# A change to a kernel

A Trainium2 kernel in raw Bass. Each change is traced through the code before it is run; then its result is given, and at the end why.

## The inputs

From the reference program:

~~~python
D_MODEL = 1024
BATCH = 1
SEQ = 256
DEPTH = 1
CHUNK = 64
GMLP_BLOCK = 128
GMLP_GROUPS = 4
GMLP_WIDTH = D_MODEL
GMLP_GROUP_DIM = GMLP_WIDTH // GMLP_GROUPS
SB_HEADS = 16
SB_HEAD_DIM = 64
SB_WIDTH = SB_HEADS * SB_HEAD_DIM
SB_QBLOCK = 128
D_FF = 2816
N_BRANCHES = 2
D_IN = 2 * GMLP_WIDTH + 3 * SB_WIDTH + N_BRANCHES * D_MODEL
EPS = 1e-6
DEPTH_2 = 2
N_HEADS = 16
HEAD_DIM = D_MODEL // N_HEADS
D_FF_2 = 4 * D_MODEL
N_A_LAYERS = DEPTH_2 // 2
N_B_LAYERS = DEPTH_2 - N_A_LAYERS
MOBA_BLOCK = 256
MOBA_TOPK = 3
MOBA_Q_CHUNK = 16
FOX_Q_BLOCK = 128
RMS_EPS = 1e-6
NEG_INF = -1e30
_drawn_inputs = setup_inputs
def setup_inputs(seed=0):
    out = dict(first_inputs(seed))
    for name, value in second_inputs(seed + 1).items():
        if name != "x":
            out[name + "_2"] = value
    return out
def setup_inputs(seed=0):
    import zlib
    import numpy as np
    out = dict(_drawn_inputs(seed))
    spreads = {}
    factors = {'b_gate': 5.164,
     'gmlp_ln_g': 4.17,
     'gmlp_ln_b': 3.738,
     'ff2_norm': 2.975,
     'attn_norm_2': 8.0,
     'kv_norm_2': 8.0,
     'mlp_norm_2': 3.553,
     'final_norm_2': 2.854}
    for name, (base, spread) in spreads.items():
        noise = np.random.default_rng([zlib.crc32(name.encode()), seed]).standard_normal(out[name].shape)
        drawn = base * np.exp(spread * noise) if base else spread * noise
        out[name] = __import__('jax').numpy.asarray(drawn.astype(out[name].dtype))
    for name, factor in factors.items():
        out[name] = (out[name] * factor).astype(out[name].dtype)
    return out
~~~

## The kernel

This version passes the check below. Parts that the changes do not touch are left out, as marked.

~~~python
from contextlib import ExitStack
import numpy as np
import concourse.bass as bass
from concourse import mybir
from concourse.alu_op_type import AluOpType as ALU
ACT = mybir.ActivationFunctionType
F32 = mybir.dt.float32
F32R = mybir.dt.float32r
BF16 = mybir.dt.bfloat16
I32 = mybir.dt.int32
AX_X = mybir.AxisListType.X
ds = bass.ds
# ... lines 13 to 16 left out
S = TOK * P
# ... lines 18 to 47 left out
def att_sems(extra):
    return {"diag_done": 1, "rbc_ready": 1, "rbc_done": 1, "vall_done": 4, "v_done": PAIRS, "qt_done": PAIRS,
            "kt_done": PAIRS, "z_ready": HEADS, "r_ready": HEADS, "w_done": HEADS, "y_ready": PAIRS,
# ... lines 51 to 55 left out
PHASES = [
    ("turn_ff1", TR(1, 8)), ("stat_ff1", STAT), ("ff1", ff_sems(N_FF)),
    ("turn_mix", TR(1, 8)), ("stat_mix", ROOT), ("stick", att_sems(STICK)),
# ... lines 59 to 83 left out
def unit_shapes():
    shapes = []
    for name, adds in PHASES:
# ... lines 87 to 91 left out
        elif name in ("stick", "moba", "fox"):
# ... lines 93 to 104 left out
def two_blocks(nc, x_in, ff1_norm, ff1_w_gate, ff1_w_up, ff1_w_down, mix_norm, w_in, b_gate, gmlp_ln_g,
# ... lines 106 to 109 left out
    with ctx:
# ... lines 111 to 177 left out
        c_dram = nc.dram_tensor("c_dram", [HEADS, S], F32, kind="Internal").ap()
        bank = [ctx.enter_context(nc.psum_tensor(f"bank{n}", [P, 512], F32)) for n in range(8)]
        up_bank, t_bank = bank[4:8], bank[6:8]
        q_bank, k_bank, rbc_bank = bank[0], bank[1], bank[4]
        def y_bank(phase, pr):
            return bank[4] if phase == "stick" and pr == PAIRS - 1 else bank[3]
        landed = [sem(f"landed{n}") for n in range(RAW)]
        s = {name: sem(name) for name in (
# ... lines 186 to 191 left out
            "abs_done", "exp_done", "ln_done", "sp_done", "spm_done", "sp_hi", "sp_lo", "w_done", "wm_done",
# ... lines 193 to 230 left out
        def _(sp):
# ... lines 232 to 304 left out
            def att_units(phase, q_w, k_w, v_w):
# ... lines 306 to 318 left out
                for pr in range(1, PAIRS):
                    pair(b + RING + 2 * pr, pr)
                    if phase == "stick":
# ... lines 322 to 349 left out
            att_units("stick", *qkv_stick)
# ... lines 351 to 367 left out
        def _(pool):
# ... lines 369 to 418 left out
            def pair(phase, pr, e, old):
# ... lines 420 to 427 left out
                if phase != "stick":
# ... lines 429 to 435 left out
            def weights(pr):
                for h in range(2):
                    pool.wait_ge(s["w_done"], 2 * pr + h + 1)
                    pool.sem_inc(s["pool_turns"], 1)
                    causal(work[2], h).then_inc(s["wm_done"], 1)
            def pairs(phase):
                if phase == "fox":
                    pool.wait_ge(s["cn_done"], 1)
                if phase != "stick":
# ... lines 445 to 448 left out
                for i in range(1, PAIRS // 2):
                    for e in range(2):
                        if phase != "stick":
                            biases(phase, 2 * i + e)
                        pair(phase, 2 * i + e, e, True)
                if phase == "stick":
                    weights(PAIRS - 1)
            pairs("stick")
# ... lines 457 to 482 left out
        def _(act):
# ... lines 484 to 560 left out
            def attention(phase, soft, turn_b, stats):
                b = at(phase, "units")
                hp = at(phase, "z_ready")
# ... lines 564 to 569 left out
                def first_part(pr, e):
                    for h in range(2):
# ... lines 572 to 578 left out
                        else:
                            act.wait_ge(s["z_ready"], hp + 2 * pr + h + 1)
# ... lines 581 to 591 left out
                def second_part(pr, e):
                    if pr:
                        act.wait_ge(s["y_ready"], at(phase, "y_ready") + pr)
                    for h in range(2):
                        act.wait_ge(s["r_ready"], hp + 2 * pr + h + 1)
                        src = t_bank[h] if soft else bank[4 + 2 * e + h]
                        act.activation(work[2][:, h, 0:3 * P], src[:, 0:3 * P], ACT.Copy if soft else ACT.Exp)\
                            .then_inc(s["w_done"], 1)
                def y_part(pr):
                    act.wait_ge(s["y_ready"], at(phase, "y_ready") + pr + 1)
                    act.activation(yt_hi[:, ds(pr, 1), :], y_bank(phase, pr)[:, 0:S], ACT.Copy).then_inc(s["y_hi"], 1)
                def cycle(c, pr, e):
                    if soft:
                        second_part(pr, e)
                        if pr:
                            y_part(pr - 1)
                        first_part(pr + 1, 1 - e)
                        hi(c + 2)
                    else:
# ... lines 611 to 613 left out
                        if pr:
                            y_part(pr - 1)
# ... lines 616 to 655 left out
                if soft:
                    y_part(PAIRS - 3)
# ... lines 658 to 661 left out
                    y_part(PAIRS - 2)
                    second_part(PAIRS - 1, 1)
                    hi(b + 28)
                    y_part(PAIRS - 1)
                else:
                    first_part(PAIRS - 1, 1)
                    y_part(PAIRS - 3)
# ... lines 669 to 671 left out
                    y_part(PAIRS - 2)
                    hi(b + 28)
                    second_part(PAIRS - 1, 1)
                    y_part(PAIRS - 1)
# ... lines 676 to 724 left out
            attention("stick", False, lambda: turned("turn_mix", 1, [(xt_hi, 1)]),
# ... lines 726 to 790 left out
        def _(dve):
            def lo(c, i=0):
                c, i = c + RING * i, 0
                if c >= UNITS:
                    return
                w = UNIT[c][0]
                dve.wait_ge(s["hi_ready"], c + 1 + RING * i)
                dve.tensor_tensor(w_lo[:, c % RING, 0:w], raw[:, c % RAW, 0:w],
                                  w_hi[:, c % RING, 0:w].bitcast(F32), ALU.subtract).then_inc(s["lo_ready"], 1)
# ... lines 800 to 878 left out
                for tok in range(TOK):
                    ins = dve.tensor_scalar(diag[:, tok, :], ident[:], rstd[:, tok:tok + 1], None, ALU.mult)
                ins.then_inc(s["diag_done"], 1)
            def squared_root(phase):
                root(phase)
                dve.wait_ge(s["rstd_done"], at(phase, "rstd_done") + 2)
                dve.tensor_tensor(rstd_sq[:], rstd[:], rstd[:], ALU.mult).then_inc(s["rsq_done"], 1)
            def add_half(phase, scale, half, last_unit):
                consumed(dve, last_unit)
                first = 2 * half if phase in ("ff1", "ff2", "mlp0", "mlp1") else 4 * half
                for tok in range(TOK):
                    v = x[:, tok, half * 512:(half + 1) * 512]
                    by = rstd_sq[:, tok:tok + 1] if scale is None else scale
                    dve.scalar_tensor_tensor(v, bank[first + tok][:], by, v, ALU.mult, ALU.add)\
                        .then_inc(s["x_done"], 1)
            def ffn_end(phase, scale, between):
                b = at(phase, "units") + dict(PHASES)[phase]["units"]
                add_half(phase, scale, 0, b - 3)
                lo(b + 2)
                between()
                add_half(phase, scale, 1, b - 1)
                lo(b + 3)
            def attention(phase, kind, turn_b, stats):
                b = at(phase, "units")
                hp = at(phase, "z_ready")
                own = at(phase, "abs_done" if kind == "stick" else "sm_done")
                def q_evac(c, e, src=q_bank):
                    consumed(dve, c)
                    dve.scalar_tensor_tensor(qt[:, e, :], src[:, 0:S], float(DH) ** -0.5, rbc[:],
                                             ALU.mult, ALU.mult).then_inc(s["qt_done"], 1)
                def k_evac(c, e, src=k_bank):
                    consumed(dve, c + 1)
                    dve.tensor_tensor(kt[:, e, :], src[:, 0:S], rbc[:], ALU.mult).then_inc(s["kt_done"], 1)
                def first_part(pr):
                    if kind == "stick":
                        return
                    for h in range(2):
                        dve.wait_ge(s["z_ready"], hp + 2 * pr + h + 1)
                        dve.wait_ge(s["bias_done"], at(phase, "bias_done") + 2 * pr + h + 1)
                        a, z, c = work[0][:, h, :], bank[4 + h], bias[:, pr % 2, h, :]
                        dve.tensor_tensor_reduce(a[:, 0:P], z[:, 0:P], c[:, 0:P], -1.0, FAR, ALU.add, ALU.min,
                                                 mx[:, h, 0:1])
                        dve.tensor_tensor_reduce(a[:, P:3 * P], z[:, P:3 * P], c[:, P:3 * P], -1.0, FAR, ALU.add,
                                                 ALU.min, mx[:, h, 1:2]).then_inc(s["sm_done"], 1)
                def second_part(pr):
                    e = pr % 2
                    for h in range(2):
                        if kind == "stick":
                            dve.wait_ge(s["ln_done"], own + 2 * pr + h + 1)
                            dve.scalar_tensor_tensor(work[1][:, h, 0:3 * P], bank[4 + 2 * e + h][:, 0:3 * P], 0.0,
                                                     work[0][:, h, 0:3 * P], ALU.max, ALU.add)\
                                .then_inc(s["sp_done"], 1)
                        else:
                            dve.wait_ge(s["p_done"], own + 2 * pr + h + 1)
                            dve.reciprocal(rinv[:, h, :], rsum[:, h, :]).then_inc(s["rs_done"], 1)
                            dve.wait_ge(s["rs_done"], own + 2 * pr + h + 1)
                            for t, cols in ((0, slice(0, P)), (1, slice(P, 3 * P))):
                                v = work[1][:, h, cols]
                                ins = dve.tensor_scalar(v, v, rinv[:, h, t:t + 1], None, ALU.mult)
                            ins.then_inc(s["pn_done"], 1)
                def halves(pr):
                    if kind != "stick":
                        return
                    for h in range(2):
                        n = 2 * pr + h + 1
                        if pr:
                            dve.wait_ge(s["r_ready"], hp + 2 * pr)
                        dve.wait_ge(s["spm_done"], at(phase, "spm_done") + n)
                        dve.tensor_copy(sp_hi[:, h, :], work[1][:, h, 0:3 * P]).then_inc(s["sp_hi"], 1)
                        dve.wait_ge(s["sp_hi"], at(phase, "sp_hi") + n)
                        dve.tensor_tensor(sp_lo[:, h, :], work[1][:, h, 0:3 * P], sp_hi[:, h, :].bitcast(F32),
                                          ALU.subtract).then_inc(s["sp_lo"], 1)
                def y_part(pr):
                    dve.wait_ge(s["y_hi"], at(phase, "y_hi") + pr + 1)
                    dve.tensor_tensor(yt_lo[:, ds(pr, 1), :], y_bank(phase, pr)[:, 0:S],
                                      yt_hi[:, ds(pr, 1), :].bitcast(F32), ALU.subtract).then_inc(s["y_lo"], 1)
                def cycle(c, pr, e):
                    first_part(pr + 1)
                    if kind != "stick" and pr:
                        y_part(pr - 1)
# ... lines 959 to 968 stand in the diff
                lo(b + 5)
                stats()
                if phase == "moba":
                    dve.wait_ge(s["rprod_done"], 1)
                diagonal(phase)
                lo(b + 6)
                if kind == "fox":
                    dve.wait_ge(s["rbc_done"], at(phase, "rbc_done") + 1)
                    dve.wait_ge(s["f_ready"], 1)
                    dve.tensor_tensor(fz, bank[5][0:HEADS, 0:S], rbc[0:HEADS, :], ALU.mult).then_inc(s["fz_done"], 1)
                    dve.wait_ge(s["fz_done"], 1)
                    dve.tensor_scalar(fm, fz, bf[:], 0.0, ALU.add, ALU.min).then_inc(s["fm_done"], 1)
                    dve.wait_ge(s["fm_done"], 1)
                    dve.wait_ge(s["fln_done"], 1)
                    dve.tensor_tensor(logft, fm, fe, ALU.subtract).then_inc(s["logft_done"], 1)
                    lo(b + 7)
                    q_evac(b + 4, 0, bank[2])
                    dve.wait_ge(s["lt_ready"], 1)
                    dve.tensor_copy(flat(logf[:]), bank[5][:, S:S + TOK * HEADS]).then_inc(s["logf_done"], 1)
                    lo(b + 8)
                    dve.wait_ge(s["c_ready"], 1)
                    dve.tensor_copy(ct[:], bank[5][0:HEADS, 0:S]).then_inc(s["ct_done"], 1)
                    dve.tensor_copy(flat(cn[:]), bank[5][:, S + TOK * HEADS:S + 2 * TOK * HEADS])\
                        .then_inc(s["cn_done"], 1)
                    k_evac(b + 4, 0, bank[3])
                    for u in (9, 10, 11):
                        lo(b + u)
                else:
                    lo(b + 7)
                    lo(b + 8)
                    dve.wait_ge(s["rbc_done"], at(phase, "rbc_done") + 1)
                    q_evac(b + 4, 0, bank[2])
                    k_evac(b + 4, 0, bank[3])
                    lo(b + 9)
                first_part(0)
                if kind != "fox":
                    lo(b + 10)
                second_part(0)
                if kind != "fox":
                    lo(b + 11)
                if kind != "fox":
                    lo(b + 12)
                halves(0)
                q_evac(b + 10, 1)
                if kind == "fox":
                    lo(b + 12)
                k_evac(b + 10, 1)
                lo(b + 13)
                for pr in range(PAIRS - 2):
                    cycle(b + 12 + 2 * pr, pr, pr % 2)
                first_part(PAIRS - 1)
                if kind == "stick":
                    second_part(PAIRS - 1)
                    y_part(PAIRS - 3)
                    halves(PAIRS - 1)
                    lo(b + 26)
                    lo(b + 27)
                    y_part(PAIRS - 2)
                    lo(b + 28)
                else:
                    y_part(PAIRS - 3)
                    second_part(PAIRS - 1)
                    lo(b + 26)
                    y_part(PAIRS - 2)
                    lo(b + 27)
                    lo(b + 28)
                y_part(PAIRS - 1)
            def chunks(phase, evac=None):
                b, n = at(phase, "units"), dict(PHASES)[phase]["units"] // RING
                def body(b, i, m0):
                    for e in range(2):
                        for j in range(1 if phase == "a_in" and e == m0 == 0 else 0, 4):
                            lo(b + 4 * e + AHEAD + j, i)
                        if evac:
                            evac(m0 + e, e, b + 4 * e + 3, i)
                if n > 1:
                    for i in range(0, n - 1):
                        body(b, i, 2 * i)
                body(b + RING * (n - 1), 0, 2 * (n - 1))
            def gate_bias(m, e, c, i):
# ... lines 1049 to 1104 left out
            attention("stick", "stick", lambda: turned("turn_mix", 1, [(xt_lo, xt_hi, 1)]),
# ... lines 1106 to 1228 left out
        def _(pe):
# ... lines 1230 to 1319 left out
                                    ins.then_inc(s["up_done"], 1)
                        ins.then_inc(s["used"], 1)
                def last_down(c, m):
                    def unit(j, toks):
                        half = j // 2
                        w = slot(c + j, 2, 1024)
                        for tok in toks:
                            for k in range(2):
                                row = (j % 2) * 2 + k
                                ins = three(bank[2 * half + tok][:], part(h_buffers(m), row, tok_cols(tok)),
                                            [v[:, k, :] for v in w], False, row == 3)
                        return ins
                    for j in range(2):
                        ready(c + j)
                        if j == 0:
                            pe.wait_ge(s["ht_lo"], at(phase, "ht_lo") + parts * (m + 1))
                        unit(j, range(TOK)).then_inc(s["used"], 1)
                    ready(c + 2)
                    unit(2, (0,))
                    ready(c + 3)
                    unit(3, (0,)).then_inc(s["tail_ready"], 1)
                    unit(2, (1,)).then_inc(s["used"], 1)
                    unit(3, (1,)).then_inc(s["used"], 1)
                def down(c, m, last):
                    for j in range(4):
                        if last and j == 3:
                            end()
                        ready(c + j)
                        if j == 0:
                            pe.wait_ge(s["ht_lo"], at(phase, "ht_lo") + parts * (m + 1))
                        half, n_k = j // 2, tiles_in // 2
                        w = slot(c + j, n_k, n_k * 512)
                        for k in range(n_k):
                            row = (j % 2) * n_k + k
                            for tok in range(TOK):
                                ins = three(bank[2 * half + tok][:], part(h_buffers(m), row, tok_cols(tok)),
                                            [v[:, k, :] for v in w], m == 0 and row == 0,
                                            last and row == tiles_in - 1)
                        ins.then_inc(s["used"], 1)
                up(b, 0, stationary(turn_phase), {1: start, 3: third})
                if gated:
                    token_rows(phase)
                for m in range(n - 1):
                    if m == 0:
                        opening()
                    up(b + RING * m + 4, m + 1)
                    if m == 0:
                        pe.wait_ge(s["g_done"], at(phase, "g_done") + 4)
                    down(b + RING * m + 8, m, False)
                if phase == "mlp1":
                    last_down(b + RING * n - 4, n - 1)
                else:
                    down(b + RING * n - 4, n - 1, True)
            def attention(phase, kind, turn_phase, turn_b, fill):
                b = at(phase, "units")
                hp = at(phase, "z_ready")
                sets = 2 if kind == "fox" else 1
                xq = (xq_hi, xq_lo) if kind == "fox" else (xt_hi, xt_lo)
                xkv = (xt_hi, xt_lo)
                def z_bank(e, h):
                    return bank[4 + 2 * e + h] if kind == "stick" else bank[4 + h]
                def project(c, n, half, banks=(q_bank, k_bank)):
                    if half == 0:
                        ready(c + n)
                    dst, src = banks[n], (xq, xkv)[n]
                    w = slot(c + n, 8, 1024)
                    for k in range(4 * half, 4 * half + 4):
                        ins = three(dst[:, 0:S], [v[:, k, :] for v in w], part(src, k, slice(0, S)),
                                    k == 0, k == KT - 1)
                    if half:
                        ins.then_inc(s["used"], 1)
                def project_pair(c):
                    for n in range(2):
                        for half in range(2):
                            project(c, n, half)
                def scores(pr, e):
                    pe.wait_ge(s["qt_done"], at(phase, "qt_done") + pr + 1)
                    pe.wait_ge(s["kt_done"], at(phase, "kt_done") + pr + 1)
                    qk = []
                    for h in range(2):
# ... lines 1400 to 1405 stand in the diff
                            pe.matmul(z[:, S:3 * P], k[:, P:S], q[:, P:S], start=False, stop=True,
                                      skip_group_check=True).then_inc(s["z_ready"], 1)
                        return
                    for q, k, z in qk:
                        pe.matmul(z[:, 0:P], q[:, 0:P], k[:, 0:P], start=True, stop=True)
                    for h, (q, k, z) in enumerate(qk):
                        ins = pe.matmul(z[:, P:3 * P], q[:, P:S], k[:, 0:S], start=False,
                                        stop=True, skip_group_check=True)
                        ins.then_inc(s["z_ready"], 1)
                def middle(pr, e):
                    if kind != "stick" and pr:
                        pe.wait_ge(s["w_done"], hp + 2 * pr)
                    for h in range(2):
                        if kind == "stick":
                            pe.wait_ge(s["sp_lo"], at(phase, "sp_lo") + 2 * pr + h + 1)
                            z = z_bank(e, h)
                            for sp in (sp_hi, sp_lo):
                                pe.matmul(z[:, 0:3 * P], ntri_r[:], sp[:, h, :], start=False, stop=True,
                                          skip_group_check=True)
                            for sp in (sp_hi, sp_lo):
                                ins = pe.matmul(z[:, P:S], nones_r[:], sp[:, h, S:3 * P], start=False, stop=True,
                                                skip_group_check=True)
                        else:
                            pe.wait_ge(s["pn_done"], at(phase, "pn_done") + 2 * pr + h + 1)
                            for o in range(3):
                                ins = pe.transpose(t_bank[h][:, o * P:(o + 1) * P],
                                                   work[1][:, h, o * P:(o + 1) * P], ident[:])
                        ins.then_inc(s["r_ready"], 1)
                def weighted(pr, e):
                    pe.wait_ge(s["v_done"], at(phase, "v_done") + pr + 1)
                    if kind == "stick":
                        pe.wait_ge(s["wm_done"], at(phase, "wm_done") + 2 * pr + 2)
                    else:
                        pe.wait_ge(s["w_done"], hp + 2 * pr + 2)
                    if pr:
                        pe.wait_ge(s["y_lo"], at(phase, "y_lo") + pr)
                    y = y_bank(phase, pr)
                    for h in range(2):
                        rows = slice(h * DH, (h + 1) * DH)
                        pe.matmul(y[rows, 0:S], vn[:, e, 0, rows], work[2][:, h, 0:S],
                                  start=True, stop=False)
                    for h in range(2):
                        rows = slice(h * DH, (h + 1) * DH)
                        ins = pe.matmul(y[rows, P:S], vn[:, e, 1, rows], work[2][:, h, S:3 * P],
                                        start=False, stop=True)
                    ins.then_inc(s["y_ready"], 1)
                def cycle(c, pr, e):
                    middle(pr, e)
                    if kind == "stick":
                        scores(pr + 1, 1 - e)
                    if pr:
                        weighted(pr - 1, 1 - e)
                    if kind != "stick":
                        scores(pr + 1, 1 - e)
                    project_pair(c)
                rows_times(b, 0, bank[0:2], xkv, first_wait=stationary(turn_phase, sets), hooks={1: turn_b})
                def gate_rows():
                    pe.wait_ge(s["wf_lo_done"], 1)
                    for k in range(KT):
                        ins = three(bank[5][0:HEADS, 0:S], [v[:, k, :] for v in (wf_hi, wf_lo)],
                                    part(xkv, k, slice(0, S)), k == 0, k == KT - 1)
                    ins.then_inc(s["f_ready"], 1)
                def gate_turns():
                    pe.wait_ge(s["logft_done"], 1)
                    for tok in range(TOK):
                        o = S + tok * HEADS
                        ins = pe.transpose(bank[5][:, o:o + HEADS], logft[:, tok * P:(tok + 1) * P],
                                           ident[0:HEADS, 0:HEADS])
                    ins.then_inc(s["lt_ready"], 1)
                def gate_sums():
                    pe.wait_ge(s["logf_done"], 1)
                    l0, l1, ctp, cnp = logf[:, 0, :], logf[:, 1, :], bank[5], bank[5][:, S + TOK * HEADS:512]
                    pe.matmul(ctp[0:HEADS, 0:P], l0, tri[:], start=True, stop=True)
                    pe.matmul(ctp[0:HEADS, P:S], l0, ones[:], start=True, stop=False)
                    pe.matmul(ctp[0:HEADS, P:S], l1, tri[:], start=False, stop=True)
                    pe.matmul(cnp[:, 0:HEADS], tri[:], l0, start=True, stop=True)
                    pe.matmul(cnp[:, HEADS:2 * HEADS], ones[:], l0, start=True, stop=False)
                    pe.matmul(cnp[:, HEADS:2 * HEADS], tri[:], l1, start=False, stop=True)\
                        .then_inc(s["c_ready"], 1)
                def first_pair(n):
                    for half in range(2):
                        project(b + 4, n, half, (bank[2], bank[3]))
                def first_scores():
                    if kind == "fox":
                        pe.wait_ge(s["cn_done"], 1)
                    scores(0, 0)
                if kind == "fox":
# ... lines 1493 to 1510 left out
                if kind == "stick":
# ... lines 1512 to 1583 left out
            attention("stick", "stick", "turn_mix", lambda: turn_x("turn_mix", 1, "ff1"), gelu_in)
# ... lines 1585 to 1635 left out
def kernel(**inputs):
# ... lines 1637 to 1640 left out
    for name in _INS:
        a = np.ascontiguousarray(inputs[name])
        arrays[f"in_{name}"] = a
        args.append(nc.dram_tensor(f"in_{name}", a.shape, mybir.dt.from_np(a.dtype), kind="ExternalInput").ap())
    args.append(nc.dram_tensor("out_x", (1, S, D), F32, kind="ExternalOutput").ap())
    two_blocks(nc, *args)
    return _run(nc, [arrays], core_ids=[0]).results[0]["out_x"]
~~~

## The check

Each version is built for the chip and then run in the instruction-level simulator with its race detector on. The run must end, and the outputs must be finite and agree with the reference within bounds. A version can fail by a data race, a semaphore race, a deadlock, NaN or inf, wrong values, a read of memory that it has not written, or a refusal by the build. The simulator fills memory that was never written with NaN and refuses most reads of bytes that still belong to an earlier tile. The race detector takes semaphore waits and drains, with what follows from them, as order. Queue order serves between TensorE's matmuls and transposes, except in the row-tile case below; on another engine it does not order a compute instruction's write after an earlier compute instruction's read, whatever the distance. It also counts as data races, when nothing orders them, two engines on one PSUM bank and 32-partition quadrant, reads included; two matmuls from different row tiles of one tiling mode into one bank and quadrant; and two Pool instructions in which different Q7 cores both read or both write the same 16 partitions, the cores being counted from each operand's start partition. A wait on an engine's compute instruction covers its earlier compute instructions. Most reads of SBUF or PSUM bytes last written under another tensor's name are refused, padding included.

## Change 1, to the kernel above

~~~diff
--- before.py
+++ after.py
@@ -959,10 +959,14 @@
                     second_part(pr + 1)
                     halves(pr + 1)
                     q_evac(c, e)
-                    lo(c + 2)
-                    if kind == "stick" and pr:
-                        y_part(pr - 1)
-                    k_evac(c, e)
+                    if kind == "stick":
+                        k_evac(c, e)
+                        lo(c + 2)
+                        if pr:
+                            y_part(pr - 1)
+                    else:
+                        lo(c + 2)
+                        k_evac(c, e)
                     lo(c + 3)
                 lo(b + 4)
                 turn_b()
@@ -1400,6 +1404,8 @@
                         rows = slice(h * DH, (h + 1) * DH)
                         qk.append((qt[rows, e, :], kt[rows, e, :], z_bank(e, h)))
                     if kind == "stick":
+                        if pr > 1:
+                            pe.wait_ge(s["w_done"], hp + 2 * pr - 2)
                         for q, k, z in qk:
                             pe.matmul(z[:, 0:S], k[:, 0:P], q[:, 0:S], start=True, stop=True)
                         for q, k, z in qk:
~~~

### Trace

1. The diff, in order.
 - VectorE `cycle(c, pr, e)`, "stick": `k_evac(c, e)` (reads `bank[1]`, writes `kt[:, e, :]`, raises `kt_done`) moves ahead of `lo(c + 2)` (writes `w_lo`) and of `y_part(pr - 1)` (reads `bank[3]`, writes `yt_lo`, raises `y_lo`).
 - The other kinds keep `lo(c + 2)`, then `k_evac`. Their `y_part` was already elsewhere.
 - TensorE `scores(pr, e)`, "stick": for `pr > 1`, a wait `w_done >= hp + 2 * pr - 2` before the writes of `z_bank(e, h)`, banks 4 to 7.

2. What did the old place of `k_evac` order? VectorE `cycle` number pr evacuates pair pr+2: `q_evac(b + 10, 1)` and `k_evac(b + 10, 1)` made pair 1 before the loop, so cycle 0 makes pair 2. `scores(pr + 2)` waits `kt_done` at pr+3. It therefore stood behind VectorE's waits on `hi_ready` (from `lo(c + 2)`) and, for pr > 0, on `y_hi` (from `y_part(pr - 1)`), both raised by ScalarE. Those waits could carry ScalarE's earlier reads of the score banks into the order. After the change `kt_done` no longer carries them.

3. Which bank access needed this? `z_bank(e, h)` is `bank[4 + 2 * e + h]`. Pair 0 uses 4 and 5, pair 1 uses 6 and 7, pair 2 uses 4 and 5 again. ScalarE `second_part(pr, e)` reads `bank[4 + 2 * e + h]` with `Exp` and raises `w_done` once per head. `scores(2)` must not start until pair 0's two Exp reads end. Without an edge that would be both an overwrite and a bank collision, which the Trainium skill's PSUM page says the chip does not arbitrate.

4. Does the new count cover it? "stick" is the first phase using these counters, and the Pool code waits `w_done` at `2 * pr + h + 1` without a base in `weights`, so hp is 0.
 - `scores(2)`: wait 2, heads 0 and 1, pair 0 complete.
 - `scores(4)`: wait 6, pairs 0 to 2, while banks 4 and 5 last held pair 2.
 - `scores(7)`: wait 12, pairs 0 to 5, while banks 6 and 7 last held pair 5.
 The increment sits on the Exp activation itself, so it signals completion of the read. The count is exact for each trip.

5. Do pairs 0 and 1 need the wait too? Their `kt_done` values come from the two `k_evac` calls before the loop, which did not move. The banks' earlier use belongs to the prior phase, and nothing there changed.

6. Other readers of those banks: VectorE `second_part(pr)` reads them for the max, before `halves(pr)`, which raises `sp_lo`. TensorE `middle(pr)` waits on that before it adds to the bank, and the Exp waits `r_ready`. The `w_done` wait thus covers VectorE's read as well. ScalarE's `first_part` reads precede `ln_done`, on which VectorE waits.

7. Can the new wait deadlock? TensorE cycle pr runs `middle(pr)`, `scores(pr + 1)`, `weighted(pr - 1)`, `project_pair(c)`. `scores(pr + 1)` waits for ScalarE `second_part(pr - 1)`, which waits `y_ready >= pr - 1` and `r_ready` to 2·pr.
 - pr = 1: `y_ready` not needed, `r_ready` 2 from `middle(0)`, issued earlier.
 - pr = 4: `y_ready` 3 from `weighted(2)` in cycle 3, `r_ready` 8 from `middle(3)`. Both earlier.
 - scores(7): `second_part(5)` needs `weighted(4)` and `middle(5)`, both earlier.
 ScalarE's exact cycle order lies partly in left-out lines. Its `first_part(pr)` needs `z_ready` of `scores(pr)`, already issued. A bank-safe old version must already have had this Exp before this scores call, so the wait names an order already required.

8. Can the moved `k_evac` deadlock? It waits `consumed(dve, c + 1)`, thus `project_pair(c)` in TensorE cycle pr, behind `weighted(pr - 1)`. That waits `y_lo >= pr - 1`. At pr = 1 it is `weighted(0)`, no wait. At pr = 2, `weighted(1)` wants `y_lo` 1, raised by `y_part(0)` in VectorE cycle 1, the previous trip. At pr = 5, `y_lo` 4 comes from `y_part(3)` in cycle 4. The postponed `y_part(pr - 1)` is first needed by `weighted(pr)`, one TensorE cycle later.

9. Does the projection need the postponed `lo(c + 2)`? `project_pair(c)` needs units c and c+1. For pr = 0, c = b+12: `lo(b + 12)` and `lo(b + 13)` stand before the loop. For pr = 1, c = b+14: cycle 0 did `lo(b + 14)` and `lo(b + 15)`. In general, units c and c+1 are the former trip's `lo(c + 2)` and `lo(c + 3)`. No circle forms. The sequence of `lo` units, and hence the values of `lo_ready`, is unchanged.

10. `kt[:, e, :]` overwrite: pair pr+2 takes the half read by `scores(pr)`. VectorE's `q_evac` and `consumed` waits come after TensorE cycle pr, in which `scores(pr)` is already past. `consumed(dve, c + 1)` stands inside `k_evac` and moves with it. Within the loop, `k_bank` is rewritten only by the next `project_pair`, after `scores(pr + 2)` waited on this evacuation's `kt_done`.

11. `bank[3]`: `weighted(pr)` writes it after `y_lo >= pr`, which requires VectorE's read of pair pr-1, and that read waited on `y_hi`. These edges are direct and do not depend on `k_evac`. The last pair's `bank[4]` write waits `wm_done` 16, raised by Pool after `w_done` of all heads. `work[2]` is rewritten by ScalarE only after `y_ready`, again a direct wait.

12. Semaphore side: `w_done` is raised only on ScalarE. The added thresholds 2, 4, ..., 12 rise monotonically, and no clear is introduced. `y_lo`, `kt_done` and `qt_done` keep their own sequences on VectorE. Values computed are identical, and no operand or allocation is new.

13. Weighing: the riskiest access is the `scores(pr)` write to banks 4 to 7 against ScalarE's Exp of pair pr-2, now freed from VectorE's indirect order. The line `pe.wait_ge(s["w_done"], hp + 2 * pr - 2)` closes it with the exact count. No wait cycle was found. A remaining doubt is an indirect order relied on in left-out lines. The forecast is a pass.

Verdict before the run: it passes the check (chance of passing: 88 in 100).

### Result

The version passed the check. It also gave the right result on a Trainium2 chip.

## Why change 1 passed

A near version failed with a data race:

~~~text
PsumBankConflict: PSUM bank conflict (core 0): PE WRITE(bank4) and the earlier Activation READ(bank4) both use PSUM bank 4, partitions 0-31, and nothing orders them: the earlier instruction is Activation instruction #169 and engine PE is only synchronized with Activation instructions through #168.
Prior Instruction I-1957 : ACT Activation wait:S[r_ready]>=1 out=[dt.float32@work2_set:[[1024, 128], [1, 384]]] in=[dt.float32@bank4_set:[[512, 128], [1, 384]], 0, 1, 0] func=ActivationFunctionType.Exp  update:S[w_done]++1
[cut]
~~~

From that version to this one:

~~~diff
--- before.py
+++ after.py
@@ -1405,4 +1405,6 @@
                         qk.append((qt[rows, e, :], kt[rows, e, :], z_bank(e, h)))
                     if kind == "stick":
+                        if pr > 1:
+                            pe.wait_ge(s["w_done"], hp + 2 * pr - 2)
                         for q, k, z in qk:
                             pe.matmul(z[:, 0:S], k[:, 0:P], q[:, 0:S], start=True, stop=True)
~~~

The easiest place to break is `scores(2, 0)`. Its start matmuls write `bank[4]` and `bank[5]`, which ScalarE reads with `ACT.Exp` for pair 0. `scores` waits `kt_done`, and `k_evac` now raises it before `lo(c + 2)` and its `hi_ready` wait. In cycle 0 there is no `y_part` either. The `hi_ready` wait was likely what had covered the Exp reads, but ScalarE's cycle order is left out.

The added `pe.wait_ge(s["w_done"], hp + 2 * pr - 2)` closes this directly. At pr = 2 it waits for two increments, one from each Exp of pair 0. At pr = 7 it waits for 12, through pair 5, the last reader of banks 6 and 7.

The near version lacks only this wait. Its message names a PE write to bank4 against I-1957, the Exp with `wait:S[r_ready]>=1` and `update:S[w_done]++1`, which is pair 0, head 0. PE was ordered only through Activation #168, and this read is #169. The PE instruction is cut; likely it is the first matmul of `scores(2, 0)`.

The deciding rule, from the check and the skill's PSUM page: two engines on one bank and quadrant need an order. By its own printed waits, `second_part(pr - 1)` needs only `middle(pr - 1)` and `weighted(pr - 2)`, both issued before `scores(pr + 1)`. What stands ahead of it in ScalarE's queue is partly left out; the run that passed shows no deadlock.

The trace in hindsight. The forecast was right. Steps 3 and 4 decided it: they found the Exp read of the score banks and counted 2, 6 and 12 correctly for pairs 2, 4 and 7.

Step 5 is false in "The banks' earlier use belongs to the prior phase". `rbc_bank` is `bank[4]`, and this phase has its own `rbc_ready` and `rbc_done`. What covers it is VectorE's `rbc_done` wait before `q_evac(b + 4, 0, bank[2])`, whose `qt_done` `scores(0, 0)` awaits.

Step 2 on `hi_ready`, step 6 on `first_part` before `ln_done`, and step 7 on ScalarE's order rest on left-out lines. Step 7 also infers safety from the old version. The pass settles, for the simulator, the doubt about indirect orders in left-out lines; the chip run gave the right result.

To carry over. When an evacuation that signals another engine moves ahead of unrelated waits, list the PSUM reads those waits covered indirectly, and check that a wait or drain, or what follows from one, still covers the last reader of each reused bank.
